# Filler matmuls on the TensorEngine around expert routing and the token gather, between the RWKV output projection and the MoE loop

A Trainium2 kernel in raw Bass, reviewed for correctness before it was run.

## The reference

~~~python
import jax, jax.numpy as jnp
from jax import lax
import numpy as np
D_MODEL = 1024
BATCH = 1
SEQ = 256
DEPTH = 2
DEC_BATCH = 8
DEC_SEQ = 4
PAST_LEN = 1024
PAGE_SIZE = 128
N_EVEN = (DEPTH + 1) // 2
N_ODD = DEPTH // 2
HEAD_DIM = 64
N_Q_HEADS = 8
N_KV_HEADS = 2
Q_PER_KV = N_Q_HEADS // N_KV_HEADS
ROT_DIM = HEAD_DIM // 4
ROPE_THETA = 500000.0
N_IDX_HEADS = 4
IDX_DIM = 64
TOPK_MAX = 256
Q_BLOCK = 128
ATTN_DIM = N_Q_HEADS * HEAD_DIM
KV_DIM = N_KV_HEADS * HEAD_DIM
CONV_DIM = D_MODEL // 2
CONV_W = 3
IN_EVEN_SIZES = (ATTN_DIM, KV_DIM, KV_DIM, N_IDX_HEADS * IDX_DIM, IDX_DIM, N_IDX_HEADS, CONV_DIM, CONV_DIM, CONV_DIM)
IN_EVEN_DIM = sum(IN_EVEN_SIZES)
IN_EVEN_SPLITS = tuple(int(c) for c in np.cumsum(IN_EVEN_SIZES)[:-1])
OUT_EVEN_DIM = ATTN_DIM + CONV_DIM
RWKV_HEAD = 64
RWKV_HEADS = D_MODEL // RWKV_HEAD
LORA_W = 64
LORA_A = 64
LORA_G = 128
GN_EPS = 64e-5
D_FF = 2816
N_EXPERTS = 8
TOP_K_EXPERTS = 2
RMS_EPS = 1e-6
RWKV_NAMES = ('rwkv_mu', 'rwkv_w_rkv', 'rwkv_w0', 'rwkv_w1', 'rwkv_w2', 'rwkv_a0', 'rwkv_a1', 'rwkv_a2',
              'rwkv_g1', 'rwkv_g2', 'rwkv_k_k', 'rwkv_k_a', 'rwkv_r_k', 'rwkv_ln_w', 'rwkv_ln_b', 'rwkv_w_o')
kernel_name = 'dsa_shortconv_rwkv7_moe_step'
def rms_norm(x, g):
    xf = x.astype(jnp.float32)
    xf = xf * lax.rsqrt(jnp.mean(xf * xf, axis=-1, keepdims=True) + RMS_EPS)
    return (xf * g.astype(jnp.float32)).astype(x.dtype)
def partial_rope(x, pos):
    half = ROT_DIM // 2
    inv_freq = ROPE_THETA ** (-jnp.arange(half, dtype=jnp.float32) / half)
    ang = pos.astype(jnp.float32)[:, None] * inv_freq[None, :]
    cos = jnp.cos(ang)[:, None, :]
    sin = jnp.sin(ang)[:, None, :]
    xr = x[..., :ROT_DIM].astype(jnp.float32)
    x1, x2 = xr[..., :half], xr[..., half:]
    rot = jnp.concatenate([x1 * cos - x2 * sin, x2 * cos + x1 * sin], axis=-1)
    return jnp.concatenate([rot.astype(x.dtype), x[..., ROT_DIM:]], axis=-1)
def take_rows(rows, idx):
    return jax.vmap(lambda r, i: r[i])(rows, idx)
def project_even(xn, pos, w_in):
    B, T, _ = xn.shape
    h = xn @ w_in
    q, k, v, iq, ik, iw, cb, cc, ch = jnp.split(h, IN_EVEN_SPLITS, axis=-1)
    q = partial_rope(q.reshape(B, T, N_Q_HEADS, HEAD_DIM), pos)
    k = partial_rope(k.reshape(B, T, N_KV_HEADS, HEAD_DIM), pos)
    v = v.reshape(B, T, N_KV_HEADS, HEAD_DIM)
    iq = partial_rope(iq.reshape(B, T, N_IDX_HEADS, IDX_DIM), pos)
    ik = partial_rope(ik[:, :, None, :], pos)[:, :, 0]
    return q, k, v, iq, ik, iw, cb, cc, ch
def index_scores(iq, ik, iw):
    s = jnp.einsum('bthd,bsd->bths', iq, ik).astype(jnp.float32) * (IDX_DIM ** -0.5)
    w = iw.astype(jnp.float32) * (N_IDX_HEADS ** -0.5)
    return jnp.einsum('bths,bth->bts', jax.nn.relu(s), w)
def sparse_attend(q, k_sel, v_sel, valid):
    B, T = q.shape[:2]
    qg = q.reshape(B, T, N_KV_HEADS, Q_PER_KV, HEAD_DIM)
    s = jnp.einsum('btgrd,btkgd->btgrk', qg, k_sel).astype(jnp.float32) * (HEAD_DIM ** -0.5)
    s = jnp.where(valid[:, :, None, None, :], s, -jnp.inf)
    p = jax.nn.softmax(s, axis=-1).astype(v_sel.dtype)
    o = jnp.einsum('btgrk,btkgd->btgrd', p, v_sel)
    return o.reshape(B, T, ATTN_DIM)
def prompt_sparse_attention(q, k, v, iq, ik, iw):
    B, T = q.shape[:2]
    n_sel = min(TOPK_MAX, T // 4)
    key_pos = jnp.arange(T)
    def block(i):
        t0 = i * Q_BLOCK
        qb = lax.dynamic_slice_in_dim(q, t0, Q_BLOCK, axis=1)
        iqb = lax.dynamic_slice_in_dim(iq, t0, Q_BLOCK, axis=1)
        iwb = lax.dynamic_slice_in_dim(iw, t0, Q_BLOCK, axis=1)
        tq = t0 + jnp.arange(Q_BLOCK)
        causal = key_pos[None, :] <= tq[:, None]
        scores = jnp.where(causal[None], index_scores(iqb, ik, iwb), -jnp.inf)
        _, sel = lax.top_k(scores, n_sel)
        valid = sel <= tq[None, :, None]
        return sparse_attend(qb, take_rows(k, sel), take_rows(v, sel), valid)
    out = lax.map(block, jnp.arange(T // Q_BLOCK))
    return jnp.transpose(out, (1, 0, 2, 3)).reshape(B, T, ATTN_DIM)
def sample_sparse_attention(q, k_new, v_new, iq, ik_new, iw, cache_k, cache_v, cache_ik, page_table):
    Bd, Tn = q.shape[:2]
    past = page_table.shape[1] * PAGE_SIZE
    n_keys = past + Tn
    n_sel = min(TOPK_MAX, n_keys // 4)
    ik_past = cache_ik[page_table].reshape(Bd, past, IDX_DIM).astype(ik_new.dtype)
    ik_all = jnp.concatenate([ik_past, ik_new], axis=1)
    tq = past + jnp.arange(Tn)
    causal = jnp.arange(n_keys)[None, :] <= tq[:, None]
    scores = jnp.where(causal[None], index_scores(iq, ik_all, iw), -jnp.inf)
    _, sel = lax.top_k(scores, n_sel)
    valid = sel <= tq[None, :, None]
    in_past = (sel < past)[..., None, None]
    sp = jnp.minimum(sel, past - 1)
    phys = take_rows(page_table, sp // PAGE_SIZE) * PAGE_SIZE + sp % PAGE_SIZE
    sn = jnp.clip(sel - past, 0, Tn - 1)
    k_pool = cache_k.reshape(-1, N_KV_HEADS, HEAD_DIM)
    v_pool = cache_v.reshape(-1, N_KV_HEADS, HEAD_DIM)
    k_sel = jnp.where(in_past, k_pool[phys].astype(k_new.dtype), take_rows(k_new, sn))
    v_sel = jnp.where(in_past, v_pool[phys].astype(v_new.dtype), take_rows(v_new, sn))
    return sparse_attend(q, k_sel, v_sel, valid)
def short_conv(cb, cc, ch, conv_w, prev):
    T = cb.shape[1]
    u = jnp.concatenate([prev.astype(cb.dtype), cc * ch], axis=1)
    y = sum(conv_w[j] * u[:, j:j + T] for j in range(CONV_W))
    return cb * y, u[:, T:]
def swiglu(x, w_gate, w_up, w_down):
    return (jax.nn.silu(x @ w_gate) * (x @ w_up)) @ w_down
def moe_swiglu(x, w_router, w_gate, w_up, w_down):
    logits = (x @ w_router).astype(jnp.float32)
    top_val, top_idx = lax.top_k(logits, TOP_K_EXPERTS)
    gate = jax.nn.softmax(top_val, axis=-1)
    combine = jnp.einsum('btk,btke->bte', gate, jax.nn.one_hot(top_idx, N_EXPERTS, dtype=jnp.float32)).astype(x.dtype)
    out = jnp.zeros_like(x)
    for e in range(N_EXPERTS):
        out = out + combine[..., e:e + 1] * swiglu(x, w_gate[e], w_up[e], w_down[e])
    return out
def rwkv7_time_mix(xn, shift_prev, wkv_prev, mu, w_rkv, w0, w1, w2, a0, a1, a2, g1, g2,
                   k_k, k_a, r_k, ln_w, ln_b, w_o):
    B, T, D = xn.shape
    f32 = jnp.float32
    x_prev = jnp.concatenate([shift_prev[:, None].astype(xn.dtype), xn[:, :-1]], axis=1)
    xx = x_prev - xn
    xr, xw, xk, xv, xa, xg = [xn + xx * mu[i] for i in range(6)]
    r = xr @ w_rkv[0]
    k = xk @ w_rkv[1]
    v = xv @ w_rkv[2]
    w_log = -jax.nn.softplus(-(w0 + jnp.tanh(xw @ w1) @ w2).astype(f32)) - 0.5
    decay = jnp.exp(-jnp.exp(w_log))
    a = jax.nn.sigmoid(a0 + (xa @ a1) @ a2)
    g = jax.nn.sigmoid(xg @ g1) @ g2
    def heads(z):
        return z.reshape(B, T, RWKV_HEADS, RWKV_HEAD).astype(f32)
    kk = heads(k * k_k)
    kk = kk * lax.rsqrt(jnp.maximum(jnp.sum(kk * kk, axis=-1, keepdims=True), 1e-24))
    k = k * (1 + (a - 1) * k_a)
    rh, kh, vh, ah, wh = heads(r), heads(k), heads(v), heads(a), heads(decay)
    def step(S, inp):
        r_t, w_t, k_t, v_t, kk_t, a_t = inp
        sa = jnp.einsum('bhvk,bhk->bhv', S, -kk_t)
        S = S * w_t[:, :, None, :] + sa[..., None] * (kk_t * a_t)[:, :, None, :] + v_t[..., None] * k_t[:, :, None, :]
        return S, jnp.einsum('bhvk,bhk->bhv', S, r_t)
    seq = tuple(jnp.swapaxes(z, 0, 1) for z in (rh, wh, kh, vh, kk, ah))
    S, y = lax.scan(step, wkv_prev.astype(f32), seq)
    y = jnp.swapaxes(y, 0, 1)
    mean = jnp.mean(y, axis=-1, keepdims=True)
    var = jnp.mean(jnp.square(y - mean), axis=-1, keepdims=True)
    y = (y - mean) * lax.rsqrt(var + GN_EPS)
    y = y * ln_w.astype(f32).reshape(RWKV_HEADS, RWKV_HEAD) + ln_b.astype(f32).reshape(RWKV_HEADS, RWKV_HEAD)
    y = y + jnp.sum(rh * kh * r_k.astype(f32), axis=-1, keepdims=True) * vh
    out = (y.reshape(B, T, D).astype(xn.dtype) * g) @ w_o
    return out, xn[:, -1], S.astype(wkv_prev.dtype)
def trunk(x, pos, conv_prev, shift_prev, wkv_prev, attend, p):
    rows_k, rows_v, rows_ik, conv_new, shift_new, wkv_new = [], [], [], [], [], []
    for layer in range(DEPTH):
        i = layer // 2
        if layer % 2 == 0:
            xn = rms_norm(x, p['norm_mix_even'][i])
            q, k, v, iq, ik, iw, cb, cc, ch = project_even(xn, pos, p['w_in_even'][i])
            attn = attend(i, q, k, v, iq, ik, iw)
            conv, conv_state = short_conv(cb, cc, ch, p['conv_w'][i], conv_prev[i])
            x = x + jnp.concatenate([attn, conv], axis=-1) @ p['w_out_even'][i]
            x = x + swiglu(rms_norm(x, p['norm_ffn_even'][i]), p['ffn_gate'][i], p['ffn_up'][i], p['ffn_down'][i])
            rows_k.append(k)
            rows_v.append(v)
            rows_ik.append(ik)
            conv_new.append(conv_state)
        else:
            xn = rms_norm(x, p['norm_mix_odd'][i])
            mix, shift_state, wkv_state = rwkv7_time_mix(xn, shift_prev[i], wkv_prev[i], *(p[n][i] for n in RWKV_NAMES))
            x = x + mix
            x = x + moe_swiglu(rms_norm(x, p['norm_ffn_odd'][i]), p['moe_router'][i], p['moe_gate'][i],
                               p['moe_up'][i], p['moe_down'][i])
            shift_new.append(shift_state)
            wkv_new.append(wkv_state)
    y = rms_norm(x, p['norm_final'])
    return (y, jnp.stack(rows_k), jnp.stack(rows_v), jnp.stack(rows_ik), jnp.stack(conv_new),
            jnp.stack(shift_new), jnp.stack(wkv_new))
def setup_inputs(seed: int = 0) -> dict:
    key = jax.random.key(seed)
    ks = iter(jax.random.split(key, 64))
    def nrm(shape, scale):
        return jax.random.normal(next(ks), shape, jnp.float32) * scale
    def gain(shape):
        return 1.0 + nrm(shape, 0.05)
    n_pages = PAST_LEN // PAGE_SIZE
    used = DEC_BATCH * n_pages
    n_pool = used + max(1, used // 4)
    E, O = N_EVEN, N_ODD
    D, H, N = D_MODEL, RWKV_HEADS, RWKV_HEAD
    return {
        'x_prompt': nrm((BATCH, SEQ, D), 1.0),
        'x_sample': nrm((DEC_BATCH, DEC_SEQ, D), 1.0),
        'cache_k': nrm((E, n_pool, PAGE_SIZE, N_KV_HEADS, HEAD_DIM), 1.0),
        'cache_v': nrm((E, n_pool, PAGE_SIZE, N_KV_HEADS, HEAD_DIM), 1.0),
        'cache_idx_k': nrm((E, n_pool, PAGE_SIZE, IDX_DIM), 1.0),
        'state_conv': nrm((E, DEC_BATCH, CONV_W - 1, CONV_DIM), 1.0),
        'state_shift': nrm((O, DEC_BATCH, D), 1.0),
        'state_wkv': nrm((O, DEC_BATCH, H, N, N), 0.5),
        'page_table': jax.random.permutation(next(ks), n_pool)[:used].reshape(DEC_BATCH, n_pages).astype(jnp.int32),
        'norm_mix_even': gain((E, D)),
        'w_in_even': nrm((E, D, IN_EVEN_DIM), D ** -0.5),
        'conv_w': nrm((E, CONV_W, CONV_DIM), CONV_W ** -0.5),
        'w_out_even': nrm((E, OUT_EVEN_DIM, D), OUT_EVEN_DIM ** -0.5),
        'norm_ffn_even': gain((E, D)),
        'ffn_gate': nrm((E, D, D_FF), D ** -0.5),
        'ffn_up': nrm((E, D, D_FF), D ** -0.5),
        'ffn_down': nrm((E, D_FF, D), D_FF ** -0.5),
        'norm_mix_odd': gain((O, D)),
        'rwkv_mu': jax.random.uniform(next(ks), (O, 6, D), jnp.float32),
        'rwkv_w_rkv': nrm((O, 3, D, D), D ** -0.5),
        'rwkv_w0': nrm((O, D), 0.5),
        'rwkv_w1': nrm((O, D, LORA_W), D ** -0.5),
        'rwkv_w2': nrm((O, LORA_W, D), 0.5 * LORA_W ** -0.5),
        'rwkv_a0': nrm((O, D), 0.1),
        'rwkv_a1': nrm((O, D, LORA_A), D ** -0.5),
        'rwkv_a2': nrm((O, LORA_A, D), LORA_A ** -0.5),
        'rwkv_g1': nrm((O, D, LORA_G), D ** -0.5),
        'rwkv_g2': nrm((O, LORA_G, D), LORA_G ** -0.5),
        'rwkv_k_k': 0.85 + nrm((O, D), 0.05),
        'rwkv_k_a': gain((O, D)),
        'rwkv_r_k': nrm((O, H, N), 0.1),
        'rwkv_ln_w': gain((O, D)),
        'rwkv_ln_b': nrm((O, D), 0.02),
        'rwkv_w_o': nrm((O, D, D), D ** -0.5),
        'norm_ffn_odd': gain((O, D)),
        'moe_router': nrm((O, D, N_EXPERTS), D ** -0.5),
        'moe_gate': nrm((O, N_EXPERTS, D, D_FF), D ** -0.5),
        'moe_up': nrm((O, N_EXPERTS, D, D_FF), D ** -0.5),
        'moe_down': nrm((O, N_EXPERTS, D_FF, D), D_FF ** -0.5),
        'norm_final': gain((D,)),
    }
def reference(x_prompt, x_sample, cache_k, cache_v, cache_idx_k, state_conv, state_shift, state_wkv, page_table,
              norm_mix_even, w_in_even, conv_w, w_out_even, norm_ffn_even, ffn_gate, ffn_up, ffn_down,
              norm_mix_odd, rwkv_mu, rwkv_w_rkv, rwkv_w0, rwkv_w1, rwkv_w2, rwkv_a0, rwkv_a1, rwkv_a2,
              rwkv_g1, rwkv_g2, rwkv_k_k, rwkv_k_a, rwkv_r_k, rwkv_ln_w, rwkv_ln_b, rwkv_w_o,
              norm_ffn_odd, moe_router, moe_gate, moe_up, moe_down, norm_final):
    p = dict(norm_mix_even=norm_mix_even, w_in_even=w_in_even, conv_w=conv_w, w_out_even=w_out_even,
             norm_ffn_even=norm_ffn_even, ffn_gate=ffn_gate, ffn_up=ffn_up, ffn_down=ffn_down,
             norm_mix_odd=norm_mix_odd, rwkv_mu=rwkv_mu, rwkv_w_rkv=rwkv_w_rkv, rwkv_w0=rwkv_w0,
             rwkv_w1=rwkv_w1, rwkv_w2=rwkv_w2, rwkv_a0=rwkv_a0, rwkv_a1=rwkv_a1, rwkv_a2=rwkv_a2,
             rwkv_g1=rwkv_g1, rwkv_g2=rwkv_g2, rwkv_k_k=rwkv_k_k, rwkv_k_a=rwkv_k_a, rwkv_r_k=rwkv_r_k,
             rwkv_ln_w=rwkv_ln_w, rwkv_ln_b=rwkv_ln_b, rwkv_w_o=rwkv_w_o, norm_ffn_odd=norm_ffn_odd,
             moe_router=moe_router, moe_gate=moe_gate, moe_up=moe_up, moe_down=moe_down, norm_final=norm_final)
    B, T = x_prompt.shape[:2]
    Tn = x_sample.shape[1]
    past = page_table.shape[1] * PAGE_SIZE
    pos_prompt = jnp.arange(T, dtype=jnp.int32)
    pos_sample = past + jnp.arange(Tn, dtype=jnp.int32)
    conv0 = jnp.zeros((N_EVEN, B, CONV_W - 1, CONV_DIM), x_prompt.dtype)
    shift0 = jnp.zeros((N_ODD, B, D_MODEL), x_prompt.dtype)
    wkv0 = jnp.zeros((N_ODD, B, RWKV_HEADS, RWKV_HEAD, RWKV_HEAD), state_wkv.dtype)
    def attend_prompt(i, q, k, v, iq, ik, iw):
        return prompt_sparse_attention(q, k, v, iq, ik, iw)
    def attend_sample(i, q, k, v, iq, ik, iw):
        return sample_sparse_attention(q, k, v, iq, ik, iw, cache_k[i], cache_v[i], cache_idx_k[i], page_table)
    y_prompt, k_p, v_p, ik_p, conv_p, shift_p, wkv_p = trunk(
        x_prompt, pos_prompt, conv0, shift0, wkv0, attend_prompt, p)
    y_sample, k_s, v_s, ik_s, conv_s, shift_s, wkv_s = trunk(
        x_sample, pos_sample, state_conv, state_shift, state_wkv, attend_sample, p)
    return (y_prompt, y_sample, k_p, v_p, ik_p, k_s, v_s, ik_s, conv_p, conv_s, shift_p, shift_s, wkv_p, wkv_s)
_drawn_inputs = setup_inputs
def setup_inputs(seed=0):
    import zlib
    import numpy as np
    out = dict(_drawn_inputs(seed))
    spreads = {}
    factors = {}
    for name, (base, spread) in spreads.items():
        noise = np.random.default_rng([zlib.crc32(name.encode()), seed]).standard_normal(out[name].shape)
        drawn = base * np.exp(spread * noise) if base else spread * noise
        out[name] = __import__('jax').numpy.asarray(drawn.astype(out[name].dtype))
    for name, factor in factors.items():
        out[name] = (out[name] * factor).astype(out[name].dtype)
    return out
~~~

## The kernel before

This version passed the check below.

Parts that the change does not touch are left out, as marked.

~~~python
from contextlib import ExitStack
import numpy as np
import concourse.bass as bass
from concourse import mybir
F32 = mybir.dt.float32
I32 = mybir.dt.int32
U32 = mybir.dt.uint32
ALU = mybir.AluOpType
ACT = mybir.ActivationFunctionType
AX = mybir.AxisListType
P = 128
D = 1024
KC = D // P
TP = 256
NB, TS = 8, 4
NS = NB * TS
T = TP + NS
TILES = ((0, 128), (128, 128), (256, NS))
HD = 64
NQ, NKV, NIH = 8, 2, 4
PAST, PAGE, NPG = 1024, 128, 8
NK = PAST + TS
SEL_P, SEL_S = 64, 256
CONV = 512
FF = 2816
FC = FF // P
NE = 8
RH = 16
POOL_ROWS = 48
CH = 64
NCH = TP // CH
CAP = 96
EPS = 1e-6
GN_EPS = 64e-5
NEG = -1.0e30
TAKEN = -3.0e38
ROWS = 16
TOK = PAGE // ROWS
RING = 11
SLOT = 1024
SBUF_END = 229344
FH = FF // 2
FQ = FH // 4
NM = FQ // 32
PART = RING * SLOT
assert PART == KC * FH == NM * D
Q0, K0, V0, IQ0, IK0, IW0, CB0, CC0, CH0 = 0, 512, 640, 768, 1024, 1088, 1092, 1604, 2116
VEC_NAMES = ["norm_mix_even", "norm_ffn_even", "norm_mix_odd", "norm_ffn_odd", "mu", "rwkv_w0", "rwkv_a0",
             "rwkv_k_k", "rwkv_k_a", "rwkv_r_k", "rwkv_ln_w"]
VEC = {}
# ... lines 51 to 58 left out
def constants():
    p = np.arange(P)
    c = {}
    c["ident"] = np.eye(P)
    c["row16"] = np.tile((p % ROWS)[:, None], (1, 8))
    c["ones"] = np.ones((P, P))
# ... lines 65 to 71 left out
    pos = np.concatenate([np.arange(TP), np.tile(PAST + np.arange(TS), NB)]).astype(np.float32)
# ... lines 73 to 93 left out
    c["head_of"] = np.tile(np.arange(NIH)[None] == (p % 32 // TS)[:, None], (1, 2))
# ... lines 95 to 112 left out
    c["slots"] = np.tile(np.arange(P)[None], (P, 1))
# ... lines 114 to 118 left out
CONSTS = constants()
COL = {}
# ... lines 121 to 124 left out
NCOL = _at
IN_JOBS = [("ik", [(IK0, HD), (IW0, NIH)]), ("iq0", [(IQ0, 128)]), ("iq1", [(IQ0 + 128, 128)]), ("k", [(K0, 128)])]
# ... lines 127 to 165 left out
def build(nc, I, O):
    LAST = NE - 1
    expert_rows = nc.dram_tensor("expert_rows", (LAST * CAP, D), F32, kind="Internal").ap()
    token_rows = nc.dram_tensor("token_rows", (T, D), F32, kind="Internal").ap()
# ... lines 170 to 183 left out
    def sem(name):
        return ctx.enter_context(nc.semaphore(name))
    ring = [sbt(f"ring{i}", [P, SLOT]) for i in range(RING)]
    cst = sbt("cst", [P, NCOL])
    C = {k: cst[:, a:b] for k, (a, b) in COL.items()}
    vecT = sbt("vecT", [P, 2 * P + 64])
# ... lines 190 to 193 left out
    bk = [nc.alloc_psum_tensor(f"bk{i}", [P, 512], F32) for i in range(8)]
# ... lines 195 to 217 left out
    SEG = SEL_S + 1
# ... lines 219 to 276 left out
    BK = sbt("BK", [P, KC, 2 * T])
    AR = sbt("AR", [P, KC, 2 * T], at=starts["xn2"])
# ... lines 279 to 282 left out
    TX = T + NB
# ... lines 284 to 287 left out
    LORA_RANK = (HD, HD, P)
    LORA_COL = (0, P, 2 * P)
    lh = sbt("lh", [P, 3, T], at=starts["BK"] + 9216)
    e_last = sbt("e_last", [P, KC, 1 + NB], at=starts["BK"] + 9216 + 4096)
    shift_rows = sbt("shift_rows", [1 + NB, D], at=starts["BK"] + 9216 + 5120)
    rmask = sbt("rmask", [P, T], at=starts["cst"] + 4 * COL["cos"][0])
    rn = sbt("rn", [P, T], at=starts["rs"])
    head_of = sbt("head_of", [P, 2, 2, HD], at=starts["cst"] + 4 * COL["sin"][0])
    assert COL["sin"][0] + 4 * HD <= COL["delta_mask"][0]
    quarter = lambda c: slice(32 * (c % 4), 32 * (c % 4) + 32)
# ... lines 298 to 300 left out
    PC = sbt("PC", [P, KC, NCH])
    PS = sbt("PS", [P, KC, NB])
    gst = sbt("gst", [P, 3, RH])
    gst2 = sbt("gst2", [P, 3, RH])
    HEADS = [P, 2, 2, KC]
    L = sbt("L", HEADS + [CH], at=starts["t1"])
    Y = sbt("Y", HEADS + [CH], at=starts["cum"])
    X = sbt("X", HEADS + [CH], at=starts["aT"])
    M = sbt("M", HEADS + [CH], at=starts["mx"])
    Cj = [sbt(f"Cj{i}", HEADS + [CH], at=starts[n]) for i, n in enumerate(("lwT", "cumx"))]
    GK = sbt("GK", HEADS + [P], at=starts["rT"])
    AW = sbt("AW", HEADS + [P], at=starts["lwT"])
    BG = sbt("BG", HEADS + [P], at=starts["mx"])
    TU = sbt("TU", HEADS + [P], at=starts["BK"])
    Vt = sbt("Vt", HEADS + [CH], at=starts["aT"])
    Kt = sbt("Kt", HEADS + [CH], at=starts["t1"])
    FT = sbt("FT", [P, NCH - 1, KC, P], at=starts["lwT"])
# ... lines 318 to 323 left out
    RO_AT = [starts[n] + 4 * SLOT * i for n in ("AR", "GK") for i in range(4)]
# ... lines 325 to 337 left out
    WY = sbt("WY", [P, KC, HD], at=small + 8192)
# ... lines 339 to 354 left out
    assert starts["rs"] == ends["ms"]
    w_rt = sbt("w_rt", [P, KC, NE], at=starts["cst"] + 4 * (COL["causal"][1] - KC * NE))
    gain_f = sbt("gain_f", [P, D], at=starts["cst"] + 4 * COL["cos"][0])
    assert COL["cos"][0] + D <= COL["causal"][1] - KC * NE
    lg = sbt("lg", [P, 3, NE])
# ... lines 360 to 367 left out
    NIT = NE * (T // CAP)
# ... lines 369 to 375 left out
    N_BLK = T // CAP
# ... lines 377 to 401 left out
    N_OUT = OUT_1 + 1 + 3
    SCATTER = ((0, 0), (0, 1), (1, 0), (1, 1), (2, 0), (2, 1))
    MIXED = 6 * KC
    DONE_AT = (2, 4, 6)
# ... lines 406 to 454 left out
    IDX_OK, IDX_MM, SEL_OK = 3, 3, 2
    tokens_out, token_in = ik_in[0], k_in
    IK_IN, K_IN = 16 * 8, 16 * 4
# ... lines 458 to 462 left out
    NIN = len(IN_JOBS)
    N_ATT = 9
    QUOTA_AT = 20
    RIK, RIQ, RK, RQ = 0, 1, 3, 4
# ... lines 467 to 476 left out
    LOW = (HD, HD, P)
# ... lines 478 to 494 left out
    PHASES = ("gate0", "up0", "gate1", "up1", "down0", "down1")
    PART_OF = (2, 0, 1) * 2
    USES_AT = [0]
    for ph in PHASES:
        USES_AT.append(USES_AT[-1] + (NM if ph.startswith("down") else KC) - 1)
    USES_E = USES_AT[-1]
# ... lines 501 to 543 left out
    GRP = ((0, 1), (2, 3), (4, 5))
    DELTA = ["V0", "V1", "b0", "b1", "b2", "b3", "G00", "G01", "G10", "G11", "A0", "A1", "W0", "W1", "B0", "B1", "K0", "K1",
# ... lines 546 to 559 left out
    HALF_NB = NB // 2 * HD
    K_BANKS = [((2, 3), (4, 5), (6, 7))[hp % 3] for hp in range(KC)]
    OUT_BANK = lambda c: (6, 7, 4, 5)[c % 4]
# ... lines 563 to 565 left out
    ON_POOL = (2, 5, 7)
# ... lines 567 to 601 left out
    def _(sp):
        HEAD_COLS = COL["ones"][1]
        sp.dma_start(cst[:, 0:HEAD_COLS], I["consts"][:, 0:HEAD_COLS]).then_inc(ident_in, 16)
        for h in range(2):
            sp.dma_start(xT[:, 4 * h:4 * h + 4], I["xT"][:, 4 * h:4 * h + 4]).then_inc(xT_in[h], 16)
# ... lines 607 to 609 left out
        EARLY = 3
        for n in range(EARLY):
            matrix_load(n)
        sp.dma_start(cst[:, HEAD_COLS:], I["consts"][:, HEAD_COLS:]).then_inc(cst_in, 16)
        sp.dma_start(pair_c[:], I["pairings"]).then_inc(cst_in, 16)
        for n, (name, rows_, cols_, freed_by, value) in enumerate(plan.items):
# ... lines 616 to 668 left out
    def _(pe):
# ... lines 670 to 692 left out
        def turn_ikeys(bs):
            for b in bs:
# ... lines 695 to 697 left out
                for m in range(TOK // 2):
                    last = nc.tensor.transpose(bk[(0, 5)[b % 2]][:, m * P:(m + 1) * P],
                                               ik_pages[:, b, 2 * m:2 * m + 2].rearrange("p a d -> p (a d)"), C["ident"])
                last.then_inc(ikT_mm, 1)
        def turn_keys(n):
# ... lines 703 to 708 left out
            for m in range(4):
                last = nc.tensor.transpose(bk[(0, 5)[half]][:, m * P:(m + 1) * P], k_pages[:, b, 4 * half + m], C["ident"])
            last.then_inc(kT_mm, 1)
        def prompt_index(i):
# ... lines 713 to 750 left out
        for i, (t0, tn) in enumerate(TILES):
            last = nc.tensor.transpose(bk[4][0:tn, 8 * i:8 * i + NIH], iwT[:, t0:t0 + tn], C["ident"][0:NIH, 0:NIH])
        last.then_inc(small_mm, 1)
        in_job(3)
# ... lines 755 to 804 left out
        for i, (t0, tn) in enumerate(TILES):
            for m, part in enumerate((rp[:, RK], raw[:, 8], rp[:, RIK])):
                last = nc.tensor.transpose(bk[1 + i][0:tn, m * P:(m + 1) * P], part[:, t0:t0 + tn], C["ident"])
        last.then_inc(turn_mm, 1)
        pe.wait_ge(qs_ok, 3)
# ... lines 810 to 832 left out
        for o in range(2):
            pe.wait_ge(pp_ok, o + 1)
            pe.wait_ge(sp_ok, 2)
            for s in range(o + 1):
                for h in range(NQ):
# ... lines 838 to 840 left out
                    last = nc.tensor.transpose(bk[turned_banks[n // 4 % 4]][:, (n % 4) * P:(n % 4 + 1) * P],
                                               probs[:, o, h, s * P:(s + 1) * P], C["ident"])
                    if n % 4 == 3:
                        last.then_inc(ppT_mm, 1)
# ... lines 845 to 878 left out
        def turn_probs(g):
# ... lines 880 to 883 left out
            for n in range(9):
                o = ((3, 2, 0), (1, 3, 2))[g][n // 4]
                at = (n % 4) * P
                w_ = P if n < 8 else TS
                last = nc.tensor.transpose(bk[o][0:w_, at:at + P], att_s[:, g, n * P:n * P + w_], C["ident"])
            last.then_inc(psT_mm, 1)
        def sample_values(g):
# ... lines 891 to 916 left out
        for c in range(4):
            last = nc.tensor.transpose(bk[4][0:2 + 2 * NB, c * P:(c + 1) * P], u_last[:, c], C["ident"])
        last.then_inc(turn_mm, 1)
        for g in range(2):
            pe.wait_ge(small_dve, done_at[f"o{g}"])
            pe.wait_ge(psT_ok, 2)
            last = nc.tensor.transpose(bk[2][:, P * g:P * g + P], o_rows[:, g], C["ident"])
        last.then_inc(small_mm, 1)
        pe.wait_ge(pvs_ok, 1)
# ... lines 926 to 933 left out
        for a in range(2):
            last = nc.tensor.transpose(bk[0][:, P * a:P * a + P], os_rows[:, a], C["ident"])
        last.then_inc(small_mm, 1)
        n0 += KC
# ... lines 938 to 994 left out
        for c in range(KC):
            last = nc.tensor.transpose(bk[(5, 0)[c // 4]][0:1 + NB, (c % 4) * P:(c % 4 + 1) * P], e_last[:, c], C["ident"])
        last.then_inc(turn_mm, 1)
        def krv_job(j):
# ... lines 999 to 1061 left out
        def turn(name, src):
            x, y = bank_of[name]
            for hp in range(KC):
                last = nc.tensor.transpose(bk[(x, y)[hp // 4]][:, (hp % 4) * P:(hp % 4 + 1) * P], src(hp), C["ident"])
            last.then_inc(d_mm, 1)
        def both(x, a, p2):
            return lambda hp: x[:, hp, TP * a + P * p2:TP * a + P * p2 + P]
        def turn_s(src, rows_):
            for hp in range(KC):
                last = nc.tensor.transpose(bk[6 + hp // 4][0:rows_, (hp % 4) * P:(hp % 4 + 1) * P], src[:, hp],
                                           C["ident"][0:P, 0:P])
            return last
        pe.wait_ge(job_ok, NIN + 48)
# ... lines 1075 to 1209 left out
                            lhs, rhs = ((BG[r, p2, par, hp, CH:P], TU[r, p2, par, hp, CH:P]),
                                        (GK[r, p2, par, hp, CH:P], Vt[r, p2, par, hp]))[term]
                            last = mm(bk[bank_of[f"y{p2}"][par]][half_(cc ^ par), hp * CH:(hp + 1) * CH], lhs, rhs,
                                      start=hp == 0 and term == 0, stop=p2 == 0 and cc == 0 and term == 1,
                                      skip_group_check=True)
        def chain(c, part):
            x = bank_of[f"c{c}"]
            for i in range(4):
                for par in range(2):
                    hp = 4 * (par ^ part) + i
                    last = mm(bk[x[par ^ part]][half_(par), i * CH:(i + 1) * CH], FT[half_(par), c - 1, hp, 0:CH],
                              Sp[half_(par), (c - 1) % 2, hp], start=True, stop=True)
            return last
        def from_state(c):
            p2 = c // 2
            for hp in range(KC):
                for par in range(2):
                    last = mm(bk[bank_of[f"y{p2}"][par]][half_(c % 2 ^ par), hp * CH:(hp + 1) * CH], FT[half_(par), c - 1, hp, CH:P],
                              Sp[half_(par), (c - 1) % 2, hp], start=False, stop=True, skip_group_check=True)
            return last
        turned_s(pe, "E")
        turn_s(W2v, 2 * NS).then_inc(sm_mm, 1)
        turned(pe, "F3")
        turned(pe, "D01")
        products(0)
        turned_s(pe, "F")
        for hp in range(KC):
            for par in range(2):
                last = mm(bk[6 + par][HD * par:HD * par + NS, hp * HD:(hp + 1) * HD], Gs[half_(par), hp, 0:NS],
                          Zs[half_(par), hp], start=True, stop=True)
        last.then_inc(sm_mm, 1)
        products(1)
        turned(pe, "D23")
        pe.wait_ge(s_ok, 1)
        chain(1, 0)
        chain(1, 1).then_inc(d_mm, 1)
        turned_s(pe, "H")
        for hp in range(KC):
            for par in range(2):
                r = slice(HD * par, HD * par + NS)
                last = mm(bk[6 + par][r, hp * HD:(hp + 1) * HD], Ys[r, hp], Ws[r, hp], start=True, stop=True)
        last.then_inc(sm_mm, 1)
        pe.wait_ge(s_ok, 2)
        chain(2, 0)
        chain(2, 1).then_inc(d_mm, 1)
        from_state(1).then_inc(d_mm, 1)
        from_state(2)
        turned_s(pe, "U")
        for hp in range(KC):
            for par in range(2):
                last = mm(bk[6 + par][half_(par), hp * HD:(hp + 1) * HD], Gs[half_(par), hp], Zs[half_(par), hp],
                          start=True, stop=True)
        last.then_inc(sm_mm, 1)
        pe.wait_ge(s_ok, 3)
        from_state(3).then_inc(d_mm, 1)
        chain(3, 0)
        chain(3, 1).then_inc(d_mm, 1)
        def new_state(hp):
            pe.wait_ge(sm_pool, sp_at[f"d{hp}"])
            for odd in range(2):
                for par in range(2):
                    r = half_(par)
                    mm(bk[K_BANKS[hp][odd]][half_(par ^ odd), 0:HALF_NB], C["ident64"][r],
                       Ss[r, hp].rearrange("p (j o v) -> p o j v", o=2, v=HD)[:, odd], start=True, stop=False,
                       skip_group_check=True)
            for b in range(NB):
                odd, at = b % 2, b // 2 * HD
                for par in range(2):
                    r = half_(par)
                    last = mm(bk[K_BANKS[hp][odd]][half_(par ^ odd), at:at + HD], BKm[r, hp, b], Zs[r, hp],
                              start=False, stop=True, skip_group_check=True)
            last.then_inc(sm_mm, 1)
        turned(pe, "y0")
        new_state(0)
        turned(pe, "y1")
        new_state(1)
        turned_s(pe, "y")
        new_state(2)
        for hp in range(3, KC):
            turned_s(pe, f"K{hp - 3}")
            new_state(hp)
        def turn_y(c, i):
            t0, tn = TILES[i]
            if i < 2:
                return nc.tensor.transpose(bk[yT_bank(c)][:, t0:t0 + tn], y_rows[:, i, c * P:(c + 1) * P], C["ident"])
            r = slice(NS * (c // 2), NS * (c // 2) + NS)
            return nc.tensor.transpose(bk[yT_bank(c)][:, t0:t0 + tn], y_s[r, P * (c % 2):P * (c % 2) + P], C["ident"][r, r])
        pe.wait_ge(gn_pool, gp_at["n0"])
        pe.wait_ge(gn_dve, gd_at["n2"])
        for c in range(4):
            if c % 2 == 0:
                turned_s(pe, f"K{c // 2 + 5}")
            turn_y(c, 0)
            turn_y(c, 2)
        pe.wait_ge(gn_dve, gd_at["n1"])
        for c in range(KC):
            if c >= 4:
                if c < 6:
                    turned_s(pe, "K7")
                elif c == 6:
                    pe.wait_ge(gn_act, ga_at["z2"])
                else:
                    pe.wait_ge(*oT_at[3])
                turn_y(c, 0)
                turn_y(c, 2)
            turn_y(c, 1).then_inc(yT_mm, 1)
        def projected(c):
            if c == 4:
                pe.wait_ge(tk_ok, 3)
            pe.wait_ge(om_ok, KC + c + 1)
            for i, (t0, tn) in enumerate(TILES):
                last = nc.tensor.transpose(bk[i][0:tn, P * (c % 4):P * (c % 4) + P], xT[:, c, t0:t0 + tn], C["ident"])
                if c % 4 == 3:
                    last.then_inc(tk_mm, 1)
            pe.wait_ge(xn_ok, 2 * KC + 2 + c + 1)
            mm(bk[3][0:NE, 0:T], w_rt[:, c], x_g[:, c % 2], start=c == 0, stop=c == KC - 1).then_inc(lg_mm, 1)
        for c in range(KC):
            if c >= 4:
                pe.wait_ge(om_ok, KC + c - 3)
            pe.wait_ge(slot_in[(n0 + c) % RING], landed[n0 + c])
            w = ro[c][:, :].rearrange("p (k n) -> p k n", k=KC)
            for k in range(KC):
                if c == 0:
                    pe.wait_ge(*oT_at[k])
                last = mm(bk[OUT_BANK(c)][:, 0:T], w[:, k], gT[:, k], start=k == 0, stop=k == KC - 1)
            last.then_inc(om_mm, 1)
            if c == 1:
                pe.wait_ge(s_ok, 4)
                turned(pe, "c3")
                for hp in range(KC):
                    last = nc.tensor.transpose(bk[bank_of["c3"][hp // 4]][0:HD, (hp % 4) * P:(hp % 4 + 1) * P],
                                               Sp[:, 1, hp], C["ident"])
                last.then_inc(turn_mm, 1)
            if c == 2:
                pe.wait_ge(turn_ok, 4)
                pe.wait_ge(rt_in, 32)
                projected(0)
            if c >= 2:
                projected(c - 1)
        projected(KC - 1)
        n0 += KC
        pe.wait_ge(gn_dve, gd_at["lgT"])
        for i, (t0, tn) in enumerate(TILES):
            last = nc.tensor.transpose(bk[3][0:tn, T + NE * i:T + NE * i + NE], lgT[:, t0:t0 + tn], C["ident"][0:NE, 0:NE])
        last.then_inc(lg_mm, 1)
        pe.wait_ge(sel2_ok, 1)
        pe.wait_ge(tk_ok, 6)
        for i, (t0, tn) in enumerate(TILES):
            for j in range(i + 1):
                jn = TILES[j][1]
                last = mm(bk[0][0:tn, NE * i:NE * i + NE], C["before" if j == i else "ones"][0:jn, 0:tn], sel[0:jn, j],
                          start=j == 0, stop=j == i)
        for j in range(3):
            jn = TILES[j][1]
            last = mm(bk[0][0:1, 4 * NE:5 * NE], C["ones"][0:jn, 0:1], sel[0:jn, j], start=j == 0, stop=j == 2)
        last.then_inc(rank_mm, 1)
        gate_bk, up_bk, down_bk = bk[0:3], bk[3:6], bk[6:8]
        def gather():
            for i in range(3):
                in_parts = xr[:, i].rearrange("p (k q d) -> p q k d", k=KC, q=4)
                for g in range(3):
                    for q in range(4):
                        last = mm(gate_bk[g // 2][32 * q:32 * q + 32, 256 * (g % 2):256 * (g % 2) + 256],
                                  pick[:, i, 32 * g:32 * g + 32], in_parts[:, q],
                                  start=i == 0 and g != 1, stop=i == 2, skip_group_check=True)
            last.then_inc(xe_mm, 1)
        def token_of_slot(blk):
            pe.wait_ge(in_slot_ok, blk + (IDX_OK + 1))
            for i in range(3):
                slots = in_slot[:, i].rearrange("p (e g s) -> p g e s", g=3, s=32)
                for g in range(3):
                    last = mm(down_bk[0][32 * g:32 * g + 32, 0:NE * 32], token_no[:, i], slots[:, g], start=i == 0, stop=i == 2)
            last.then_inc(row_mm, 1)
        def scatter(blk, g):
            i, half = SCATTER[g]
            if g == 0:
                pe.wait_ge(gt_ok, blk + 1)
                pe.wait_ge(ye_ok, blk * (2 * NE) + 2 * NE)
            if g == 1:
                pe.wait_ge(scaled_mix_then_ye, blk * (2 * NE) + MIXED + 2 * NE)
            if g >= 3:
                pe.wait_ge(sc_ok, blk * 6 + 6 + g - 2)
            t0, tn = TILES[i]
            for q in range(tn // 32):
                at = 32 * (q + half * (i == 2))
                last = mm(up_bk[g % 3][at:at + 32, :], giveT[:, t0 + 32 * q:t0 + 32 * q + 32],
                          ye[:, 512 * half:512 * half + 512], start=True, stop=True)
            last.then_inc(sc_mm, 1)
        def piece(blk, e, ph, i):
            landed_, base, step = piece_in(PART_OF[ph], i)
            pe.wait_ge(landed_, blk * (2 * NE * step) + (base + step * (2 * e + ph // 3 + 1)))
        def widen(blk, e, ph, banks, done, before_k):
            for k in range(KC):
                before_k(k)
                piece(blk, e, ph, k)
                for g in range(3):
                    for c in range(4):
                        last = mm(banks[g][32 * c:32 * c + 32, 0:FQ], xe[:, k, 32 * g:32 * g + 32],
                                  parts[PART_OF[ph]][:, FH * k + FQ * c:FH * k + FQ * c + FQ],
                                  start=k == 0, stop=k == KC - 1)
                    if k == KC - 1:
                        last.then_inc(done, 1)
                if k < KC - 1:
                    last.then_inc(piece_use, 1)
        def narrow(blk, e, ph, half):
            for m in range(NM):
                for i in range((D * m) // FH + (m > 0), (D * m + D - 1) // FH + 1):
                    piece(blk, e, ph, i)
                for g in range(3):
                    if m == 0:
                        pe.wait_ge(hid_ok, blk * (6 * NE) + FC + 6 * e + 3 * half + g + 1)
                    for q in range(4):
                        last = mm(down_bk[g // 2][32 * q:32 * q + 32, 256 * (g % 2):256 * (g % 2) + 256],
                                  hidT[:, half, g, 32 * m:32 * m + 32],
                                  parts[PART_OF[ph]][:, D * m + 256 * q:D * m + 256 * q + 256],
                                  start=half == 0 and m == 0 and g != 1, stop=half == 1 and m == NM - 1,
                                  skip_group_check=True)
                if m < NM - 1:
                    last.then_inc(piece_use, 1)
            last.then_inc(down_mm, 1)
        def expert(blk, e):
            def gate0_k(k):
                if k == 0:
                    pe.wait_ge(xe_ok, blk * (2 * NE) + 2 * e + 2)
                    pe.wait_ge(silu_ok, blk * (6 * NE) + FC + 6 * e)
            def up0_k(k):
                if k == 0 and e == 0:
                    pe.wait_ge(sc_ok, blk * 6 + 6)
            def gate1_k(k):
                if k == 0:
                    pe.wait_ge(silu_ok, blk * (6 * NE) + FC + 6 * e + 3)
            def up1_k(k):
                if k == 0:
                    pe.wait_ge(hid_ok, blk * (6 * NE) + FC + 6 * e + 3)
            widen(blk, e, 0, gate_bk, gu_mm, gate0_k)
            widen(blk, e, 1, up_bk, up_mm, up0_k)
            if e == 0:
                token_of_slot(blk)
            widen(blk, e, 2, gate_bk, gu_mm, gate1_k)
            widen(blk, e, 3, up_bk, up_mm, up1_k)
            if e:
                pe.wait_ge(ye_ok, blk * (2 * NE) + 2 * e)
                pe.wait_ge(scaled_mix_then_ye, blk * (2 * NE) + MIXED + 2 * e)
            else:
                pe.wait_ge(row_ok, blk * 3 + (SEL_OK + 1))
            narrow(blk, e, 4, 0)
            if e == LAST:
                pe.wait_ge(silu_ok, blk * (6 * NE) + FC + 6 * e + 6)
                pe.wait_ge(pick_ok, blk + 2)
                for i, (t0, tn) in enumerate(TILES):
                    last = nc.tensor.transpose(gate_bk[2][0:CAP, t0:t0 + tn], give[0:tn, i], C["ident"][0:tn, 0:tn])
                last.then_inc(gt_mm, 1)
            narrow(blk, e, 5, 1)
        pe.wait_ge(blocks_ok, 1)
        n_blocks = pe.value_load(blocks[0:1, 0:1], min_val=1, max_val=T // CAP)
        pe.wait_ge(lg_mm, KC + 1)
        pe.wait_ge(pick_ok, 1)
        gather()
        with pe.Fori(0, n_blocks) as blk:
            for e in range(NE):
                expert(blk, e)
            for g in range(6):
                scatter(blk, g)
    @block.scalar
    def _(act):
        act.wait_ge(small_dve, done_at["ones"])
        nc.scalar.copy(rstd[:], ss[:])
        act.dma_start(pg_rep[:], I["pages"]).then_inc(ids_in, 16)
        act.dma_start(vecT[:], I["vectors"]).then_inc(vec_in, 16)
        for c in range(KC):
            act.wait_ge(xT_in[c // 4], 16)
            nc.scalar.activation(sq0[:, c], xT[:, c], ACT.Square).then_inc(ss_ok, 1)
        def in_raw(j):
            act.wait_ge(job_mm, j + 1)
            if j == 0:
                nc.scalar.copy(raw[0:HD, 0], bk[1][0:HD, 0:T])
                nc.scalar.copy(raw[HD:P, 0], bk[1][0:HD, 0:T])
                nc.scalar.copy(iwT[:], bk[1][HD:HD + NIH, 0:T]).then_inc(job_ok, 1)
            else:
                nc.scalar.copy(raw[:, j], bk[1 + j % 3][:, 0:T]).then_inc(job_ok, 1)
        def ikeys(bs):
            for b in bs:
                act.wait_ge(ikT_mm, b + 1)
                nc.scalar.copy(ikeysT[:, b], bk[(0, 5)[b % 2]][:]).then_inc(ikT_ok, 1)
        def conv_in(j):
            act.wait_ge(job_mm, j + 1)
            m = j - N_ATT
            nc.scalar.copy(ccb[:, m % 3, m // 3], bk[1 + j % 3][:, 0:T]).then_inc(job_ok, 1)
        def exps(i):
            n = P * (i + 1)
            act.wait_ge(shift_ok, i + 1)
            for h in range(NQ):
                nc.scalar.activation(probs[:, i, h, 0:n], probs[:, i, h, 0:n], ACT.Exp, bias=mxp[:, i, h:h + 1],
                                     accum_out=smp[:, i, h:h + 1]).then_inc(expp_ok, 1)
        def shares(i):
            n = P * (i + 1)
            act.wait_ge(small_dve, done_at[f"sum{i}"])
            for h in range(NQ):
                last = nc.scalar.activation(probs[:, i, h, 0:n], probs[:, i, h, 0:n], ACT.Copy, scale=smp[:, i, h:h + 1])
            last.then_inc(pp_ok, 1)
        in_raw(0)
        act.wait_ge(small_dve, done_at["ms0"])
        nc.scalar.activation(rs[:], ms[:], ACT.Sqrt)
        nc.scalar.activation(rstd[:], ss[:], ACT.Sqrt).then_inc(sq0_ok, 1)
        in_raw(1)
        in_raw(2)
        ikeys(range(0, 8))
        act.wait_ge(small_mm, small_at["iw"])
        act.wait_ge(small_dve, done_at["rs2"])
        for i, (t0, tn) in enumerate(TILES):
            last = nc.scalar.activation(iw[0:tn, i, :], bk[4][0:tn, 8 * i:8 * i + NIH], ACT.Copy, scale=rstd16[0:tn, i:i + 1])
        last.then_inc(iw_ok, 1)
        for j in range(3, N_ATT):
            in_raw(j)
        for n in range(2 * NB):
            act.wait_ge(kT_mm, n + 1)
            nc.scalar.copy(keysT[:, n // 2, 512 * (n % 2):512 * (n % 2) + 512], bk[(0, 5)[n % 2]][:]).then_inc(kT_ok, 1)
        act.wait_ge(turn_mm, 1)
        for i, (t0, tn) in enumerate(TILES):
            nc.scalar.copy(rows[0:tn, i, 0], bk[1 + i][0:tn, 0:P])
            nc.scalar.activation(rows[0:tn, i, 1], bk[1 + i][0:tn, P:2 * P], ACT.Copy, scale=rstd[0:tn, i:i + 1])
            last = nc.scalar.copy(rows[0:tn, i, 2], bk[1 + i][0:tn, 2 * P:3 * P])
        last.then_inc(turn_ok, 1)
        for g in range(2):
            act.wait_ge(qk_mm, g + 1)
            for half in range(2):
                last = nc.scalar.copy(att_s[:, g, 512 * half:512 * half + 512], bk[((6, 7), (0, 5))[g][half]][:])
            last.then_inc(qk_ok, 1)
        act.wait_ge(qk_mm, 3)
        nc.scalar.copy(att_s[:, :, PAST:NK], bk[4][:, 96:96 + 2 * TS].rearrange("p (g t) -> p g t", g=2)).then_inc(qk_ok, 1)
        act.wait_ge(turn_ok, 1)
        act.dma_start(O["v_sample"][0].rearrange("b t g d -> (b t) (g d)"), rows[0:NS, 2, 1, 0:P]).then_inc(temp_out, 16)
        for name, m, w_ in (("k", 0, P), ("v", 1, P), ("idx_k", 2, HD)):
            flat_p = O[name + "_prompt"][0, 0].rearrange("(i p) g d -> p i (g d)", p=P) if m < 2 \
                else O[name + "_prompt"][0, 0].rearrange("(i p) d -> p i d", p=P)
            flat_s = O[name + "_sample"][0].rearrange("b t g d -> (b t) (g d)") if m < 2 \
                else O[name + "_sample"][0].rearrange("b t d -> (b t) d")
            act.dma_start(flat_p, rows[:, 0:2, m, 0:w_]).then_inc(out_done, 16)
            if m != 1:
                act.dma_start(flat_s, rows[0:NS, 2, m, 0:w_]).then_inc(out_done, 16)
        conv_in(9)
        conv_in(10)
        conv_in(11)
        act.wait_ge(temp_out, 16)
        act.dma_start(v_new[:], O["v_sample"][0].rearrange("b t g d -> t b (g d)")).then_inc(vnew_in, 16)
        exps(0)
        conv_in(12)
        conv_in(13)
        exps(1)
        conv_in(14)
        shares(0)
        conv_in(15)
        conv_in(16)
        shares(1)
        for j in range(17, NIN):
            conv_in(j)
        for n in range(6):
            act.wait_ge(ppT_mm, n + 1)
            nc.scalar.copy(probsT[:, n // 2, 4 * (n % 2):4 * (n % 2) + 4].rearrange("p h t -> p (h t)"),
                           bk[(0, 5, 6, 7)[n % 4]][:]).then_inc(ppT_ok, 1)
        for j in range(4):
            act.wait_ge(pvp_mm, j + 1)
            nc.scalar.copy(mixT[:, j, 0:TP], bk[(1, 2, 3, 0)[j]][:, 0:TP]).then_inc(pvp_ok, 1)
        for g in range(2):
            act.wait_ge(att_ok, 2 * (g + 1))
            nc.scalar.activation(att_s[:, g], att_s[:, g], ACT.Exp, bias=mxs[:, g:g + 1],
                                 accum_out=sms[:, g:g + 1]).then_inc(exps_ok, 1)
        for g in range(2):
            act.wait_ge(psT_mm, g + 1)
            banks = ((3, 2), (1, 3))[g]
            nc.scalar.copy(pS_T[:, g, 0:4].rearrange("p n t -> p (n t)"), bk[banks[0]][:])
            nc.scalar.copy(pS_T[:, g, 4:8].rearrange("p n t -> p (n t)"), bk[banks[1]][:])
            nc.scalar.copy(pS_T[0:TS, g, 8], bk[(0, 2)[g]][0:TS, 0:P]).then_inc(psT_ok, 1)
        act.wait_ge(turn_mm, 2)
        nc.scalar.copy(conv_rows[:], bk[4][0:2 + 2 * NB, :]).then_inc(turn_ok, 1)
        act.wait_ge(turn_ok, 2)
        act.dma_start(O["conv_prompt"][0, 0], conv_rows[0:2, :]).then_inc(out_done, 16)
        act.dma_start(O["conv_sample"][0].rearrange("b j c -> (b j) c"), conv_rows[2:2 + 2 * NB, :]).then_inc(out_done, 16)
        act.wait_ge(om_ok, KC)
        rms_act(act, 0, xT, sq1)
        for f in range(FC):
            act.wait_ge(small_dve, len(done_at) + f + 1)
            if f >= 2:
                act.wait_ge(hid_ok, f - 1)
            nc.scalar.activation(sg[:, f % 2], gs[:, f % 2], ACT.Silu).then_inc(silu_ok, 1)
        act.wait_ge(out_done, 16 * OUT_0)
        for c in range(KC):
            act.wait_ge(down_ok, c + 1)
            nc.scalar.activation(sq2[:, c], xT[:, c], ACT.Square).then_inc(sq_ok, 1)
        act.wait_ge(ms_ok, 2)
        nc.scalar.activation(rs[:], ms[:], ACT.Sqrt).then_inc(sd_ok, 1)
        for i, (r, f) in enumerate(((HD, ACT.Tanh), (HD, ACT.Copy), (P, ACT.Sigmoid))):
            act.wait_ge(low_then_xx, i + 1)
            nc.scalar.activation(lh[0:r, i], lhp[0:r, i], f).then_inc(lh_ok, 1)
        for j in range(24):
            i, c = j // KC, j % KC
            act.wait_ge(job_mm, NIN + j + 1)
            src = bk[1 + j % 4][:, 0:T]
            if i < 2:
                v_ = VEC["rwkv_w0" if i == 0 else "rwkv_a0"] + c
                nc.scalar.activation((lwT, aT)[i][:, c], src, ACT.Sigmoid, bias=vecT[:, v_:v_ + 1]).then_inc(job_ok, 1)
            else:
                nc.scalar.copy(gT[:, c], src).then_inc(job_ok, 1)
        def krv(j):
# ... lines 1614 to 1813 left out
    def _(dve):
        link = chained(dve, dve_chain)
        V = nc.vector
# ... lines 1817 to 2070 left out
        for c in range(4):
            r = quarter(c)
            V.tensor_copy(head_of[r].rearrange("p h a v -> p (h a) v"),
                          C["ident"][r, 32 * c + 12:32 * c + 16].unsqueeze(2).broadcast_to([32, 4, HD]))
        V.tensor_scalar(omk[:], vecT[:, ka:ka + KC], -1.0, 1.0, ALU.mult, ALU.add)
        link(V.tensor_scalar(nka[:], vecT[:, ka:ka + KC], -1.0, None, ALU.mult))
# ... lines 2077 to 2374 left out
        def rows_of_slots(blk):
            dve.wait_ge(row_mm, blk + (IDX_MM + 1))
            for g in range(3):
                r = slice(32 * g, 32 * g + 32)
                last = V.tensor_tensor(slot_mine[r], bk[6][r, 0:NE * 32].rearrange("p (e s) -> p e s", e=NE),
                                       C["ident"][r, r].unsqueeze(1).broadcast_to([32, NE, 32]), ALU.mult)
            last.then_inc(row_ok, 1)
            dve.wait_ge(row_ok, blk * 3 + (SEL_OK + 1))
# ... lines 2383 to 2451 left out
        picks().then_inc(pick_ok, 1)
        link(V.tensor_tensor(slot_no[:], C["ident"], C["slots"], ALU.mult))
        link(V.tensor_reduce(row_ss[:, 0, 0:1], slot_no[:], AX.X, ALU.add))
        for i in range(3):
# ... lines 2456 to 2511 left out
    def _(pool):
        link = chained(pool, pool_chain)
        G = nc.gpsimd
# ... lines 2515 to 2583 left out
        G_ = nc.gpsimd
# ... lines 2585 to 2681 left out
INPUTS = ["cache_k", "cache_v", "cache_idx_k", "moe_router", "moe_gate", "moe_up",
          "moe_down", "norm_final"]
OUTPUTS = [("y_prompt", (1, TP, D)), ("y_sample", (NB, TS, D)), ("k_prompt", (1, 1, TP, NKV, HD)),
# ... lines 2685 to 2711 left out
def kernel(**inputs):
# ... lines 2713 to 2716 left out
    for name, a in laid_out(inputs).items():
        arrays[f"in_{name}"] = a
        I[name] = nc.dram_tensor(f"in_{name}", a.shape, mybir.dt.from_np(a.dtype), kind="ExternalInput").ap()
    for name, shape in OUTPUTS:
        O[name] = nc.dram_tensor(f"out_{name}", shape, F32, kind="ExternalOutput").ap()
# ... lines 2722 to 2727 left out
~~~

## The change

The TensorEngine waits at several points between the output projection and the expert loop, while other engines select experts, rank tokens and build the pick matrices. A helper `unused_products(n)` issues plain 128x128 by 128x288 products of constants into PSUM bank 5, whose contents nobody needs at that time. Three run before the rank products, two after them and three after the gather. They keep the array active so that its clock is less likely to drop before the expert matmuls begin.

~~~diff
--- before.py
+++ after.py
@@ -1351,8 +1351,12 @@
         pe.wait_ge(gn_dve, gd_at["lgT"])
         for i, (t0, tn) in enumerate(TILES):
             last = nc.tensor.transpose(bk[3][0:tn, T + NE * i:T + NE * i + NE], lgT[:, t0:t0 + tn], C["ident"][0:NE, 0:NE])
         last.then_inc(lg_mm, 1)
+        def unused_products(n):
+            for i in range(n):
+                mm(bk[5][:, 0:T], C["ident"], cst[:, 0:T], start=True, stop=True)
+        unused_products(3)
         pe.wait_ge(sel2_ok, 1)
         pe.wait_ge(tk_ok, 6)
         for i, (t0, tn) in enumerate(TILES):
             for j in range(i + 1):
@@ -1362,8 +1366,9 @@
         for j in range(3):
             jn = TILES[j][1]
             last = mm(bk[0][0:1, 4 * NE:5 * NE], C["ones"][0:jn, 0:1], sel[0:jn, j], start=j == 0, stop=j == 2)
         last.then_inc(rank_mm, 1)
+        unused_products(2)
         gate_bk, up_bk, down_bk = bk[0:3], bk[3:6], bk[6:8]
         def gather():
             for i in range(3):
                 in_parts = xr[:, i].rearrange("p (k q d) -> p q k d", k=KC, q=4)
@@ -1464,8 +1469,9 @@
         n_blocks = pe.value_load(blocks[0:1, 0:1], min_val=1, max_val=T // CAP)
         pe.wait_ge(lg_mm, KC + 1)
         pe.wait_ge(pick_ok, 1)
         gather()
+        unused_products(3)
         with pe.Fori(0, n_blocks) as blk:
             for e in range(NE):
                 expert(blk, e)
             for g in range(6):
~~~

## The check

The check is the build for the chip, then a run in the instruction-level simulator with its race detector on. The run must end, and the outputs must be finite and agree with the reference within bounds. The ways it can end:

A. it passes
B. a data race: two accesses to the same memory (SBUF, PSUM or DRAM) that nothing orders, a PSUM bank conflict among them
C. a semaphore race: a wait that different increments can meet, or an increment or clear that is not ordered with a wait and can change what the wait sees
D. deadlock or hang: instructions wait on each other for ever, whether the build finds the cycle, the simulator stops, or the run times out
E. NaN or inf turns up in an output or on the way
F. wrong values: finite, but they differ from the reference by more than the check allows
G. a read of memory that was never written or still holds another tile's data, or an access out of bounds
H. the build refuses the kernel: no space, an operand or instruction that the hardware rules do not allow, or a check of the builder such as low-precision accumulation
I. the chip stops the program with an error

## The review, before the run

**Bank 5, earlier contents.** The new products write `bk[5][:, 0:T]`. The last visible use of that bank before them is the output projection at c = 7, since `OUT_BANK` is `(6, 7, 4, 5)[c % 4]`. Its sums are consumed into `xT[:, 7]`. `projected(KC - 1)` executes `pe.wait_ge(om_ok, KC + c + 1)`, which is 16, before the first filler in program order.

The same semaphore already licenses bank reuse at c >= 4 through `pe.wait_ge(om_ok, KC + c - 3)`. An om_ok count therefore means the bank has been evacuated.

Earlier users of bank 5, such as `K_BANKS` and possibly `yT_bank`, must be drained before c = 3 writes the bank. All `oT_at[k]` are waited for at c = 0. The `c3` transposes are closed by `pe.wait_ge(turn_ok, 4)`.

**Bank 5, neighbours in time.**
- Token transposes use banks 0 to 2.
- Logits and their transposes use bank 3.
- Rank sums use bank 0.
- `gather()` uses `gate_bk`, banks 0 and 1.

None of these is bank 5, so no DVE or ACT read of live data should meet a filler there.

**Bank 5, later contents.** `up_bk = bk[3:6]`, so bank 5 is next written by `widen(blk, e, 1, up_bk, ...)` for g = 2. That is a later instruction of the same engine, so the order is program order. Each of its four 32-partition outputs has `start=k == 0`.

The Trainium skill's page "PSUM — Partial Sum Buffer" says such a start clears the written-bits of the bank in those quadrants, then overwrites. Filler values cannot be added into an expert's sum. DVE reads the bank only after `up_mm`, which the fillers do not raise.

**Accumulation groups.** Projection c = 7 closes with `stop=k == KC - 1`. Every filler is `start=True, stop=True`, so no group stays open. The unusual starts in `gather` and `narrow` (`g != 1`) depend on bits in banks 0 and 6, which are untouched.

**Semaphores.** The helper has no wait and no `then_inc`. It does not assign the outer `last`, and it is called after `last.then_inc(lg_mm, 1)` and `last.then_inc(rank_mm, 1)`. All counts stay as before: `lg_mm` KC + 1, `rank_mm` 1, and the block formulas. The third call is outside `pe.Fori`, so it runs once whatever `n_blocks` is. No wait can become unsatisfiable.

**Operands.** `C["ident"]` is [128,128], `cst[:, 0:T]` is [128,288] and the output is [128,288]. All are fp32, and 288 columns fit the 512 of a bank. Both DMAs into `cst` together cover every column, so nothing is unwritten. Columns 0:264 are `ident` (128), `row16` (8) and `ones` (128), loaded by the first DMA.

**Least trusted place.** Columns 264:288 of `cst` lie past `HEAD_COLS`. The tensor has overlays: `rmask` and `gain_f` start at `COL["cos"][0]`, `head_of` at `COL["sin"][0]`, and `w_rt` near the end of `causal`. If `cos` began below column 288, the filler would read bytes that `rmask` or `gain_f` also names, which would be a fault even though the product is discarded.

`ones` ends at 264, so 24 further columns before `cos` suffice. The omitted lines between `ones` and `pos` have room for a 128-wide matrix such as the rotary pair swap, which partition-major features need. That would put `cos` at 392 or later. This is inference, but the likely reading.

The tail comes from the second load, on `cst_in`. The engine has used constants beyond the head, such as `ident64`, long before this point, so that load is ordered already.

**Numerics.** The discarded product is finite if the constants are, and nothing reads it.

Chances: A 0.93, B 0.03, C 0.005, D 0.005, E 0.005, F 0.01, G 0.005, H 0.01, I 0.00.

Forecast: A

## The result

The version passed the check.

## An earlier try

An earlier version of this change failed with a data race:

~~~text
RaceCondition: Single-core race (core 0)
WRITE(slot_no_238) without proper synchronization with prior op READ(xT_62) which is PE instruction #3530, but this WRITE is only synchronized with PE instructions through #3529.
Prior Instruction I-6320 :  PE Matmult out=[dt.float32@bk5_set:[[512, 128], [1, 288]]] in=[dt.float32@xT_62_set:[[2304, 128], [1, 288]], dt.float32@cst_60_set:[[2946, 128], [1, 128]]] start_tensor_calc=True stop_tensor_calc=True tile_size=(128, 128) tile_position=(0, 0) 
Current Instruction I-14590 : DVE TensorTensor out=[dt.float32@slot_no_238_set:[[128, 128], [1, 128]]] in=[dt.float32@cst_60_set:[[2946, 128], [1, 128]], dt.float32@cst_60_set+2818:[[2946, 128], [1, 128]]] op=AluOpType.mult  update:S[dve_chain]++1
~~~

From that version to this one:

~~~diff
--- before.py
+++ after.py
@@ -1348,19 +1348,19 @@
                 projected(c - 1)
         projected(KC - 1)
         n0 += KC
         pe.wait_ge(gn_dve, gd_at["lgT"])
         for i, (t0, tn) in enumerate(TILES):
             last = nc.tensor.transpose(bk[3][0:tn, T + NE * i:T + NE * i + NE], lgT[:, t0:t0 + tn], C["ident"][0:NE, 0:NE])
         last.then_inc(lg_mm, 1)
         def unused_products(n):
             for i in range(n):
-                mm(bk[5][:, 0:T], C["ident"], xT[:, i], start=True, stop=True)
+                mm(bk[5][:, 0:T], C["ident"], cst[:, 0:T], start=True, stop=True)
         unused_products(3)
         pe.wait_ge(sel2_ok, 1)
         pe.wait_ge(tk_ok, 6)
         for i, (t0, tn) in enumerate(TILES):
             for j in range(i + 1):
                 jn = TILES[j][1]
                 last = mm(bk[0][0:tn, NE * i:NE * i + NE], C["before" if j == i else "ones"][0:jn, 0:tn], sel[0:jn, j],
                           start=j == 0, stop=j == i)
         for j in range(3):
~~~

## Which parts matter

Each of these was run through the same check:

- the change without its part at lines 1366 to 1366 (from `gate_bk, up_bk, down_bk = bk[0:3], bk[3:6], bk[6:8]`) of the kernel before: passed the check
- the change without its part at lines 1468 to 1468 (from `with pe.Fori(0, n_blocks) as blk:`) of the kernel before: passed the check

## Why

**Operands of the fillers.** This is where the change was fragile, and the earlier try decides it. That version streamed `xT[:, i]`. The race detector reported `WRITE(slot_no_238)` against `READ(xT_62)`, so `slot_no` lies on bytes of `xT`.

The write is the DVE line `link(V.tensor_tensor(slot_no[:], C["ident"], C["slots"], ALU.mult))`, which follows `picks().then_inc(pick_ok, 1)`. It was "only synchronized with PE instructions through #3529", and the read was #3530.

The fillers had extended the life of `xT` on the TensorEngine past the last point that DVE had waited for. They carry no `then_inc`, so another engine can learn that they are done only from a later PE increment.

The tool text shows the `xT` operand at offset 0, so the read belongs to an `i` = 0 product. Each of the three calls has one, and the text does not say which call it was.

**Why `cst[:, 0:T]` holds.** The only change from the failing version is the moving operand. `C["ident"]` starts at column 0, as the tool text shows by naming `cst_60_set` without an offset.

The identity is still needed later in any case: `rows_of_slots` reads `C["ident"][r, r]`, and the last expert transposes `give` with `C["ident"][0:tn, 0:tn]`. The rank products read `C["ones"]`.

The overlays on `cst` whose addresses are visible start at `COL["cos"][0]`, at `COL["sin"][0]`, or near the end of `causal`. The column numbers are in lines left out. The passing run shows that nothing unordered writes columns 0 to 287 around the fillers. An operand range reaching into `gain_f` could meet its writer in the same way as `xT` met `slot_no`, if nothing orders that writer against the fillers (not run).

**Bank 5 before the fillers.** The output projection at c = 7 writes `bk[5]`, by `OUT_BANK = lambda c: (6, 7, 4, 5)[c % 4]`. The call `projected(KC - 1)` waits `pe.wait_ge(om_ok, KC + c + 1)`, that is 16, before the first filler. The line `pe.wait_ge(om_ok, KC + c - 3)` already uses the same semaphore to permit reuse of an output bank. The nearby work uses other banks: 3 for logits, 0 for ranks, 0 and 1 for the gather.

**Bank 5 after the fillers.** `up_bk` is `bk[3:6]`, so the next visible writer of bank 5 is `widen(blk, e, 1, up_bk, ...)` on the same engine, later in program order. Its first product in each quadrant has `start=k == 0`, so a filler value is overwritten, not summed.

Fillers aimed at bank 0 after the rank products could overwrite the rank sums before they are read, and after `gather()` the gathered rows (not run).

**Counts.** The helper raises and waits for nothing. It is called after the `then_inc` on `lg_mm`, on `rank_mm` and inside `gather()`, so no increment moves to a filler. The third call stands before `pe.Fori`, so it runs once for any `n_blocks`.

**Parts left out.** Without the second call the kernel passes, and without the third it passes. Neither is needed for correctness. The version without the first call was not run.

The evidence does not settle which call raced in the earlier try, nor the exact lines that order the `cst` loads before the fillers.

## On a chip

The pass says nothing of whether eight discarded products keep the array at its full clock; the Trainium skill's "TensorE: Matmul & The Clock Gate" ties that to a free-running window of about 3.4 µs, and no timing is shown. That the same orderings hold on a chip rests on the code's semaphores and on the passing run; no chip run is shown.

## The review in hindsight

The forecast was right. The deciding steps were the `om_ok` count of 16 for bank 5, the later `start=k == 0` on the same engine, and the choice of the filler's operand as the least trusted place. That place is the kind that broke the earlier try: a constant or activation buffer whose bytes another name overwrites.

Two steps were weaker than they read. "The helper has no wait and no `then_inc`" was counted only as safety. It also means that no engine can wait directly for the filler's reads to end, which is how the `xT` version raced with `slot_no`.

The second is "The engine has used constants beyond the head, such as `ident64`". It rests on `ident64` lying past `HEAD_COLS`. That follows if the columns are packed in the order in which `constants()` fills them, since `ones` is the third, but the packing lines are left out. The passing run supports the conclusion about the load, not that particular step.

## What to carry to other kernels

When dummy work is added to an engine, check its inputs as carefully as its output: an unused result still makes a real read, and that read can outlive the last semaphore by which another engine was allowed to reuse the bytes. Prefer an operand that later code on the same engine still reads, look for every other name placed on its address, and check what orders each writer of those bytes against the dummy read. For the output, name the last reader before and the first writer after, and check that each is ordered against the dummy work and that the writer starts a fresh accumulation.
